# A change to a kernel

A Trainium2 kernel in Tile. Each change is traced through the code before it is run; then its result is given, and at the end why.

## The inputs

From the reference program:

~~~python
D_MODEL = 1024
BATCH = 1
SEQ = 1024
DEPTH = 2
CTX_LEN = 256
GRID_W = 64
MIX_WIDTH = D_MODEL
A_WIDTH = MIX_WIDTH // 2
A_GROUPS = 4
A_GROUP_CH = A_WIDTH // A_GROUPS
A_CHUNK = 128
NA_HEADS = 8
NA_HEAD_DIM = (MIX_WIDTH - A_WIDTH) // NA_HEADS
NA_WIDTH = NA_HEADS * NA_HEAD_DIM
NA_WIN_ROWS = 8
NA_WIN_COLS = 16
O_NA_Q = 2 * A_WIDTH
O_NA_K = O_NA_Q + NA_WIDTH
O_NA_V = O_NA_K + NA_WIDTH
AB_IN_WIDTH = O_NA_V + NA_WIDTH
FN_WIDTH = MIX_WIDTH // 2
FN_GROUPS = 4
FN_GROUP_CH = FN_WIDTH // FN_GROUPS
GLA_HEADS = 4
GLA_VAL_WIDTH = MIX_WIDTH - FN_WIDTH
GLA_KEY_WIDTH = GLA_VAL_WIDTH // 2
GLA_DK = GLA_KEY_WIDTH // GLA_HEADS
GLA_DV = GLA_VAL_WIDTH // GLA_HEADS
GLA_LOW_RANK = 16
GLA_GATE_TEMP = 16.0
GLA_CHUNK = 64
O_Q = FN_WIDTH
O_K = O_Q + GLA_KEY_WIDTH
O_V = O_K + GLA_KEY_WIDTH
O_G = O_V + GLA_VAL_WIDTH
O_A = O_G + GLA_VAL_WIDTH
CD_IN_WIDTH = O_A + 2 * GLA_LOW_RANK
FFN_HIDDEN = -(-8 * D_MODEL // (3 * 256)) * 256
ROPE_BASE = 10000.0
RMS_EPS = 1e-6
~~~

The reference program's inputs, by name, type and shape:

~~~text
x: float32 [1, 1024, 1024]
c: float32 [1, 1024]
ctx: float32 [1, 256, 1024]
c_ctx: float32 [1024]
ada_w: float32 [2, 1024, 6144]
ada_b: float32 [2, 6144]
norm_mix_w: float32 [2, 1024]
norm_ffn_w: float32 [2, 1024]
ffn_w_gate: float32 [2, 1024, 2816]
ffn_w_up: float32 [2, 1024, 2816]
ffn_w_down: float32 [2, 2816, 1024]
ab_w_in: float32 [1, 1024, 2560]
ab_w_out: float32 [1, 1024, 1024]
ab_sgu_norm_w: float32 [1, 512]
ab_sgu_w: float32 [1, 4, 128, 128]
ab_sgu_b: float32 [1, 4, 128]
ab_rel_bias: float32 [1, 8, 15, 31]
cd_w_in: float32 [1, 1024, 2080]
cd_w_out: float32 [1, 1024, 1024]
cd_decay_w_fwd: float32 [1, 16, 256]
cd_decay_b_fwd: float32 [1, 256]
cd_decay_w_bwd: float32 [1, 16, 256]
cd_decay_b_bwd: float32 [1, 256]
cd_head_norm_w: float32 [1, 128]
final_norm_w: float32 [1024]
~~~

## The kernel

This version passes the check below. Parts that the changes do not touch are left out, as marked.

~~~python
from contextlib import ExitStack
from itertools import chain
import numpy as np
import concourse.bass as bass
import concourse.tile as tile
from concourse import mybir
from concourse.masks import make_identity
from concourse._compat import with_exitstack
F32 = mybir.dt.float32
F32R = mybir.dt.float32r
I32 = mybir.dt.int32
AF = mybir.ActivationFunctionType
# ... lines 13 to 16 left out
P = 128
D = 1024
KT = D // P
T = 1024
CT = 256
TA = T + CT
# ... lines 23 to 28 left out
XBLK = [(0, 512), (512, 512)]
BLK = XBLK + [(T, CT)]
# ... lines 31 to 35 left out
def mm3(nc, out, w, x, start, stop):
    (wh, wl), (xh, xl) = w, x
    nc.tensor.matmul(out, wh, xh, start=start, stop=False)
    nc.tensor.matmul(out, wh, xl, start=False, stop=False)
    nc.tensor.matmul(out, wl, xh, start=False, stop=stop)
# ... lines 41 to 43 left out
def wslab(s, src, nk, nc_, into=None):
    w = s.wp
    raw = w.tile([P, nk, nc_], F32, name="wraw", tag="wraw", bufs=s.nraw)
    s.nc.sync.dma_start(raw, src.rearrange("(k p) n -> p k n", p=P))
    hi, lo = into or [w.tile([P, nk, nc_], F32R, name=f"w{x}", tag=f"w{x}", bufs=s.nw) for x in ("hi", "lo")]
    split(s, hi, lo, raw)
    return hi, lo
def psum(s, tag, name=None):
    if tag == "s" and s.single:
        return s.pp.tile([P, 512], F32, name=name or tag, tag="q", bufs=4)
    if tag != "s":
        return s.ps.tile([P, 512], F32, name=name or tag, tag=tag, bufs=2 if tag == "t" else 1)
    if s.half is None:
        pair = psum2(s, name)
        s.half = pair[:, 512:]
        return pair[:, :512]
    half, s.half = s.half, None
    return half
# ... lines 62 to 64 left out
def tick(s, n=1):
    for _ in range(n):
        if s.bg is not None and next(s.bg, 0) == 0:
            s.bg = None
def drain(s):
    while s.bg is not None:
        tick(s)
def gemm_t(s, w, h, out, blk):
    o, n = blk
    ws, outs = (w, out) if isinstance(w, list) else ([w], [out])
    for k in range(KT):
        for w, out in zip(ws, outs):
            mm3(s.nc, out, (w[0][:, k, :], w[1][:, k, :]),
# ... lines 78 to 93 left out
    pt = psum(s, "t", "setup")
# ... lines 95 to 106 left out
    pt = psum(s, "t", "setup")
# ... lines 108 to 120 left out
def ada(s, a, l, vecs, eng):
    nc = s.nc
    for i, m in enumerate(vecs):
# ... lines 124 to 156 left out
        else:
            for v in range(2):
                for q in range(2):
                    pt = psum(s, "mo"[q], "adat")
# ... lines 161 to 169 left out
def ada_half(s, a, l, vecs):
    nc = s.nc
    for m in vecs:
        sums = s.adap.tile([P, 2, 8], F32, name="adasum", tag="adasum", bufs=1)
        for hf in range(2):
# ... lines 175 to 187 left out
            for v in range(2):
                pt = psum(s, "mo"[v], "adat")
# ... lines 190 to 213 left out
        pt = psum(s, "s", "xt")
# ... lines 215 to 234 left out
def rstd(s, xT, blk, add=None):
# ... lines 236 to 250 left out
def norm(s, xT, hT, l, which, blk, r=None, share=False):
# ... lines 252 to 278 left out
class Sums:
# ... lines 280 to 286 left out
    def operand(self, hT, i, k):
# ... lines 288 to 291 left out
        k0, o = {1: (0, 0), 2: (4, 0), 4: (4, 512), 5: (0, 512)}[i]
        return [hT[k0 + k][x][:, o:o + 512] for x in range(2)]
# ... lines 294 to 297 left out
        self.s, self.xT, self.l, self.blk, self.acc = s, xT, l, blk, None
# ... lines 299 to 367 left out
    ws = [[], []]
# ... lines 369 to 470 left out
def quad(s, feed, xs, u, out, done, ctx=None):
# ... lines 472 to 474 left out
    def beside(w, x, half):
        for k in range(4):
            mm3(nc, pc[x], (w[0][:, k, :], w[1][:, k, :]), ctx[0](4 * half + k), k == half == 0, k == 3 and half == 1)
        if half:
            ctx[1](x, pc[x])
    def product(i):
        w = feed.take()
        ps = psum(s, "s", "qp")
        for k in range(4):
            mm3(nc, ps, (w[0][:, k, :], w[1][:, k, :]), xs(i, k), k == 0, k == 3)
        if ctx and i in (1, 2, 3):
            beside(w, *{1: (0, 0), 2: (0, 1), 3: (1, 1)}[i])
        if i in (1, 2, 5, 7):
            tick(s)
# ... lines 489 to 515 left out
class Hidden:
# ... lines 517 to 519 left out
    def tile(self, tag, bufs=1, dt=F32, n=512):
        pool = self.s.fh if tag == "hu" else self.s.fp
        return pool.tile([P, n], dt, name=tag, tag=tag, bufs=bufs)
    def gated_ctx(self, x, ps):
        self.g[2, x] = self.tile(f"gc{x}", n=CT)
# ... lines 525 to 542 left out
    def plain(self, ws, hT, y):
        nc = self.s.nc
        o, n = BLK[y]
        for mats in ((0, 1),) if y == 1 else ((0,), (1,)):
            ps = {m: [psum(self.s, "t" if y == 1 and m == 0 else "s", "pg")[:, :n] for _ in range(2)] for m in mats}
            for k in KORDER if y == 1 else range(KT):
                for m in mats:
                    for x in range(2):
                        hi, lo = ws[m][x][k // 4]
                        c = slice(k % 4 * P, k % 4 * P + P)
                        mm3(nc, ps[m][x], (hi[:, c], lo[:, c]), [h[:, o:o + n] for h in hT[k]], k == 0, k == KT - 1)
            for x in range(2):
                if 0 in mats:
                    tag = "ua" if (y, x) == (1, 0) else f"gc{x}" if y == 2 else f"g{y}{x}"
# ... lines 557 to 573 left out
def last_rows(s, w, j):
    ws = {}
    for i, c in enumerate((0, 4)):
# ... lines 577 to 580 left out
        ws[c] = [[u[:, x, :].rearrange("p (k n) -> p k n", k=4) for u in (hi, lo)] for x in range(2)]
    return ws
def down_sums(s, feed, xT, hs, l, blocks, behind=None, last=False, ws=None):
    order = [(c, y, o, n) for c in (0, 4) for y, (o, n) in enumerate(blocks)]
    if last:
        order = [(c, y, o, n) for y, (o, n) in enumerate(blocks) for c in (0, 4)]
    if behind:
        order = [(c, o // 512, o, n) for o, n in TAIL for c in (0, 4)]
    ws = ws or {}
    for i, (c, y, o, n) in enumerate(order):
# ... lines 591 to 593 left out
        for k in range(4):
            ps = psum(s, "ttmo"[k], "dn")
            for x in range(2):
                hi, lo = hs[y, x]
                mm3(s.nc, ps[:, :n], [u[:, k, :] for u in ws[c][x]], (hi[:, o2], lo[:, o2]), x == 0, x == 1)
            residual(s, xT, c + k, (o, n), ps[:, :n], l, 5)
        if c == 0:
            tick(s)
        if not behind and not last and i % len(blocks) == len(blocks) - 1:
# ... lines 603 to 605 left out
def out_proj(s, w, mix, xT, l, blocks, order, norms, behind):
    q0, nq = min(order), len(order)
    kept = {}
    todo = list(zip(blocks, ((0, 2, 4, 6), (2, 4, 6, 0), (4, 6, 0, 2))))
    steps = [(blk, k0) for blk, ks in todo for k0 in ks]
    ahead, after = {0: (0, 2, 4)}, {0: (6,), 4: (0,), 8: (2,)}
    weights = lambda k: wslab(s, w[q0 * P:(q0 + nq) * P, k * P:(k + 2) * P], nq, 2 * P)
    for i, (blk, k0) in enumerate(steps):
# ... lines 614 to 616 left out
        wh, wl = kept[k0]
        ps = [psum(s, "s", "op") for _ in range(2)]
        for part in (order[:-1], order[-1:]):
            for x in range(2):
                c = slice(x * P, (x + 1) * P)
                for q in part:
                    mm3(s.nc, ps[x][:, :n], (wh[:, q - q0, c], wl[:, q - q0, c]),
                        (mix[q][0][:, o:o + n], mix[q][1][:, o:o + n]), q == order[0], q == order[-1])
        with s.tc.high_priority(offset=400 if blk != blocks[0] else 0):
# ... lines 626 to 628 left out
            for x in range(2):
                residual(s, xT, k0 + x, blk, ps[x][:, :n], l, 2)
        for x in range(2):
            norms[blk].add(k0 + x)
        if k0 == todo[i // 4][1][-1]:
            behind(blk)
def v_slab(s, w, c0, n, extra=False):
    into = [slot(s, x, (P, KT // 2, n), F32R, name="wx") for x in range(2)] if extra else None
    lo = wslab(s, w[0:D // 2, c0:c0 + n], KT // 2, n)
    hi = wslab(s, w[D // 2:D, c0:c0 + n], KT // 2, n, into)
    return [(p[0][:, k, :], p[1][:, k, :]) for p in (lo, hi) for k in range(KT // 2)]
def gemm_v(s, h, t, w, out):
    for k in range(KT):
        sl = slice(t * P, (t + 1) * P)
        mm3(s.nc, out, (h[k][0][:, sl], h[k][1][:, sl]), w[k], k == 0, k == KT - 1)
def gmlp(s, a, hT, mixd, job, beside):
    nc = s.nc
    w = a["ab_w_in"][0]
    with ExitStack() as es:
        gp = es.enter_context(s.tc.tile_pool(name="gp", bufs=1, side="right"))
        sw = gp.tile([P, 4, P], F32, name="sw", tag="ug", bufs=2)
        nc.sync.dma_start(sw, a["ab_sgu_w"][0].rearrange("g p q -> p g q"))
        pt = psum(s, "t", "swt")
# ... lines 652 to 665 left out
        for i in range(2):
            if i == 1:
                qw = proj_w(s, a, [job])
            for t in range(nt):
# ... lines 670 to 674 left out
                tick(s, t % 2)
# ... lines 676 to 680 left out
        for i in range(2):
            for t0, tn in groups:
# ... lines 683 to 690 left out
                for g in range(2 * i, 2 * i + 2):
                    ps = psum(s, "t", "gt")
                    c = slice((g % 2) * P, (g % 2 + 1) * P)
                    mm3(nc, ps[:, :tn * P], (swh[:, g, :], swl[:, g, :]), (hi[:, :tn, c], lo[:, :tn, c]), True, True)
                    nc.scalar.activation(vs[i][t0 // 4][:, :tn, c], ps[:, :tn * P].rearrange("p (t c) -> p t c", c=P),
                                         AF.Identity, bias=s.col["sgb"][:, g:g + 1])
        for j, _ in enumerate(beside):
            tick(s, j % 4 == 0)
        for i in range(2):
            if i == 0:
                uw.append(v_slab(s, w, 256, 256))
            for t0, tn in groups:
                pts = [psum(s, "t", "ut") for _ in range(2)]
                for t in range(tn):
                    ps = psum(s, "s", "gu")
                    gemm_v(s, hT, t0 + t, uw[i], ps[:, :256])
                    u = gp.tile([P, 256], F32, name="ug", tag="ug", bufs=2)
                    nc.scalar.activation(u, ps[:, :256], AF.Gelu_apprx_tanh)
                    nc.vector.tensor_tensor(u, u, vt(i, t0 + t), ALU.mult)
                    for g, pt in enumerate(pts):
                        nc.tensor.transpose(pt[:, t * P:(t + 1) * P], u[:, g * P:(g + 1) * P], s.ident)
                    tick(s, t % 4 < 3)
                for g, pt in enumerate(pts):
                    store_split(s, mixd[2 * i + g], (t0 * P, tn * P), pt[:, :tn * P])
def store_split(s, dst, blk, src, scale=None):
    o, n = blk
    hi = s.st.tile([P, 512], F32R, name="sthi", tag="sthi", bufs=s.nst)
    lo = s.st.tile([P, 512], F32R, name="stlo", tag="stlo", bufs=s.nst)
    if scale is None:
        split(s, hi[:, :n], lo[:, :n], src)
    else:
        s.nc.scalar.mul(hi[:, :n], src, scale)
        s.nc.vector.scalar_tensor_tensor(lo[:, :n], src, scale, f32(hi[:, :n]), ALU.mult, ALU.subtract)
    s.nc.sync.dma_start(dst[0][:, o:o + n], f32(hi[:, :n]))
    s.nc.sync.dma_start(dst[1][:, o:o + n], f32(lo[:, :n]))
def dpair(s, name, shape):
    return [s.dp.tile(shape, F32, name=f"{name}_{x}") for x in "hl"]
def proj_w(s, a, jobs):
    return [wslab(s, a["ab_w_in"][0][:, c0:c0 + P], KT, P) for c0, _, _ in jobs]
def proj_t(s, a, hT, jobs, bank="s", pre=None, ws=None):
    ws = ws or proj_w(s, a, jobs)
    for b, blk in enumerate(BLK):
        if pre:
            for nxt in BLK[b + (b > 0):b + 2]:
                pre(nxt)
        for i in range(0, len(ws), 3 if bank == "s" else 1):
            j = slice(i, i + (3 if bank == "s" else 1))
            ps = [psum(s, bank, "qk") for _ in ws[j]]
            gemm_t(s, ws[j], hT, [x[:, :blk[1]] for x in ps], blk)
            for x, (_, dst, scale) in zip(ps, jobs[j]):
                store_split(s, dst, blk, x[:, :blk[1]], scale)
def values_b(s, a, hT, vd, i, bank="s"):
    nc = s.nc
    ws = v_slab(s, a["ab_w_in"][0], 2048 + 256 * i, 256)
    yield 1
    for t in range(TA // P):
        ps = psum(s, bank, "av")
        sl = slice(t * P, (t + 1) * P)
        for k in range(KT):
            mm3(nc, ps[:, :256], (hT[k][0][:, sl], hT[k][1][:, sl]), ws[k], k == 0, k == KT - 1)
            if k == 3:
                yield 1
        vt = s.st.tile([P, 4, 2, 64], F32R, name="vt", tag="sthi", bufs=s.nst)
        p4 = ps[:, :256].rearrange("p (h d) -> p h d", h=4)
        nc.scalar.copy(vt[:, :, 0, :], p4)
        nc.vector.tensor_tensor(vt[:, :, 1, :], p4, f32(vt[:, :, 0, :]), ALU.subtract)
        nc.sync.dma_start(vd[i][t], f32(vt.rearrange("p h x d -> p h (x d)")))
        yield 1
def proj_steps(s, a, hT, jobs):
    for job in jobs:
        _, dst, scale = job
        w, = proj_w(s, a, [job])
        for blk in BLK:
            o, n = blk
            ps = psum(s, "m", "qk")
            for k in range(KT):
                mm3(s.nc, ps[:, :n], (w[0][:, k, :], w[1][:, k, :]),
                    (hT[k][0][:, o:o + n], hT[k][1][:, o:o + n]), k == 0, k == KT - 1)
                if k < KT - 1 and k % (2 if n == 512 else 4) == (1 if n == 512 else 3):
# ... lines 770 to 785 stand in the diff
            sel = 0 if o < T else 1
            s.nc.vector.scalar_tensor_tensor(x[:, :n], ps[:, :n], s.mod[l][:, 16 + k, sel:sel + 1], x[:, :n],
                                             ALU.mult, ALU.add)
            s.nc.sync.dma_start(xd[k][:, o:o + n], x[:, :n])
            yield 1
def bias_rows(s, a, pool, rbd):
    rb = pool.tile([120, P], F32, name="rb")
    s.nc.gpsimd.memset(rb, 0.0)
    s.nc.sync.dma_start(rb[:, 48:79], a["ab_rel_bias"][0].rearrange("h i j -> (h i) j"))
    for h in range(NH):
        r = slice(15 * h, 15 * h + 15)
        s.nc.sync.dma_start(rbd[r], rb[r].rearrange("r (o c) -> r o c", o=1).to_broadcast([15, 64, P]))
        yield 1
def natten(s, a, hT, qd, kd, vd, rbd, beside, dst, done):
    nc = s.nc
    nt = TA // P
    with ExitStack() as es:
        ap = es.enter_context(s.tc.tile_pool(name="ap", bufs=1, side="right"))
        cmask = ap.tile([P, 64], F32, name="cmask")
        nc.sync.dma_start(cmask, a["k_cmask"])
        def load(h):
            p, r = h // 2, 64 * (h % 2)
            kk = slot(s, h % 2, dt=F32R, name="kk")
            for x in range(2):
                nc.sync.dma_start(f32(kk[64 * x:64 * x + 64, :]), kd[p][x][r:r + 64, :])
            vv = slot(s, 2 + h % 2, (P, nt, P), F32R, name="vv")
            nc.sync.dma_start(f32(vv), vd[h // 4][:, :, h % 4, :].rearrange("t p e -> p t e"))
            eb = ap.tile([P, 14, 64], F32, name="eb", tag="eb", bufs=2)
            for q in range(2):
                off = rbd[:].offset + (h * 15 + 1 - q) * 64 * P + 63
                nc.sync.dma_start(eb[64 * q:64 * q + 64], bass.AP(tensor=rbd[:].tensor, offset=off,
                                                                 ap=[[P - 1, 64], [64 * P, 14], [1, 64]]))
            return p, r, kk, vv, eb
        def masked(head):
            eb = head[-1]
            nc.vector.tensor_tensor(eb, eb, cmask.rearrange("p (o k) -> p o k", o=1)
                                    .to_broadcast([P, 14, 64]), ALU.add)
            ib = ap.tile([P, 9, 64], F32, name="ib", tag="ib", bufs=1)
            nc.gpsimd.tensor_scalar(ib, eb[:, 2:11, :], 1.0, 1.0, ALU.mult, ALU.mult)
            nc.gpsimd.memset(ib[64:128, 0, :], NEG)
            nc.gpsimd.memset(ib[0:64, 8, :], NEG)
            return *head, ib
        def scores(qq, kk, x0, xn, bias):
            sp = psum2(s, "sp")
            parts = [(0, T, CT)]
            if xn:
                parts += [(256, x0, 256), (512, x0 + 256, xn - 256)]
            for o, t0, n in parts:
                for x in range(2):
                    nc.tensor.matmul(sp[:, o:o + n], qq[:, x, :], kk[:, t0:t0 + n], start=x == 0, stop=x == 1)
            y = ap.tile([P, 832], F32, name="y", tag="y", bufs=3)
            st = ap.tile([P, 8], F32, name="sst", tag="sst", bufs=4)
            nc.vector.tensor_reduce(st[:, 0:1], sp[:, :256], AX.X, ALU.max)
            if xn:
                nc.vector.tensor_tensor_reduce(y[:, 256:256 + xn], sp[:, 256:256 + xn], bias, 1.0, -3e38,
                                               ALU.add, ALU.max, st[:, 1:2])
                nc.vector.tensor_scalar(st[:, 2:3], st[:, 0:1], st[:, 1:2], -1.0, ALU.max, ALU.mult)
                nc.scalar.activation(y[:, 256:256 + xn], y[:, 256:256 + xn], AF.Exp, bias=st[:, 2:3],
                                     accum_out=st[:, 4:5])
            else:
                nc.vector.tensor_scalar(st[:, 2:3], st[:, 0:1], -1.0, None, ALU.mult)
            nc.scalar.activation(y[:, :256], sp[:, :256], AF.Exp, bias=st[:, 2:3], accum_out=st[:, 3:4])
            if xn:
                nc.vector.tensor_tensor(st[:, 3:4], st[:, 3:4], st[:, 4:5], ALU.add)
            nc.vector.reciprocal(st[:, 5:6], st[:, 3:4])
            nc.gpsimd.tensor_scalar(y[:, :256 + xn], y[:, :256 + xn], st[:, 5:6], 1.0, ALU.mult, ALU.mult)
            return y
        def queries(b0, head):
            p, r, _, _, eb, ib = head
            qq = ap.tile([P, 2, 256], F32R, name="qq", tag="qq", bufs=QA+1)
            for x in range(2):
                for y in range(2):
                    nc.sync.dma_start(f32(qq[64 * y:64 * y + 64, x, :]),
                                      qd[p][(x + y) % 2][r:r + 64, b0 * P:(b0 + 2) * P])
            info = []
            for i in (b0, b0 + 1):
                if b0 >= T // P:
                    info.append((0, 0, None))
                else:
# ... lines 865 to 875 left out
        def turn(y, b, x0, xn, place):
# ... lines 877 to 882 left out
            for c0 in range(0, len(tiles), 4):
                grp = tiles[c0:c0 + 4]
                pt = psum(s, "t", "pt")
                for jj, (c, n, sl) in enumerate(grp):
# ... lines 887 to 898 left out
        def values(b0, head, o_ps, place):
# ... lines 900 to 909 left out
            for q, (sl, kt, ba, bz, n) in enumerate(ops):
# ... lines 911 to 923 left out
        heads = [masked(load(0))]
        pairs = [(h, b0) for h in range(NH) for b0 in range(0, nt, 2)]
        tiles = []
        def front(j):
# ... lines 928 to 930 left out
            return scores(qq[:, :, b * P:(b + 1) * P], heads[h][2], *info[b])
        o_ps = place = None
        def ask(m):
            if m < len(pairs):
                tiles.append(queries(pairs[m][1], heads[pairs[m][0]]))
# ... lines 936 to 938 left out
        tick(s, 7)
        for j in range(2 * len(pairs) + 1):
# ... lines 941 to 945 left out
            if j % 2 == 0:
                if place:
# ... lines 948 to 951 left out
                    values(pb0, heads[ph], o_ps[:, 256 * n:256 * (n + 1)], place)
# ... lines 953 to 961 left out
            if h + 1 < NH and j % 2:
                if b0 == LD0:
                    heads.append(load(h + 1))
                if b0 == 4:
                    heads[-1] = masked(heads[-1])
def cd_values(s, a, hT, vd, pre):
# ... lines 968 to 971 left out
    with ExitStack() as es:
        cv = es.enter_context(s.tc.tile_pool(name="cv", bufs=1, side="right"))
        ws = []
# ... lines 975 to 988 left out
        for t0 in range(0, nt, 4):
            ts = range(t0, min(t0 + 4, nt))
            pre(BLK[t0 // 4])
            for i in range(2):
                pss = [psum(s, "s", "va") for _ in ts]
                for k in range(KT):
                    for t, ps in zip(ts, pss):
                        sl = slice(t * P, (t + 1) * P)
                        mm3(nc, ps[:, :272], (hT[k][0][:, sl], hT[k][1][:, sl]), ws[KT * i + k],
# ... lines 998 to 1005 left out
def cd_in(s, a, hT, gl):
# ... lines 1007 to 1010 left out
    with ExitStack() as es:
        qp = es.enter_context(s.tc.tile_pool(name="qp", bufs=1, side="right"))
        def project(name, pt):
            c0 = (768 if name == "k" else 512) + P * pt
            wt = wslab(s, w[:, c0:c0 + P], KT, P)
            for o, n in BLK if name == "k" else XBLK:
# ... lines 1017 to 1058 left out
        for d, pt in pairs:
# ... lines 1060 to 1069 left out
        for d, pt in pairs:
# ... lines 1071 to 1085 left out
        ahead = [wslab(s, w[:, g * P:(g + 1) * P], KT, P) for g in range(2)]
# ... lines 1087 to 1092 left out
def gla_states(s, a, hT, gl, vd, fd, ahead):
# ... lines 1094 to 1098 left out
    with ExitStack() as es:
        gp = es.enter_context(s.tc.tile_pool(name="gs", bufs=1, side="right"))
# ... lines 1101 to 1108 left out
        def products(pt, t0, kts):
# ... lines 1110 to 1112 left out
            for d in range(2):
                kt, j0 = kts[d]
                st = sts[d][pt]
                ps = psum(s, "mo"[d], "kv")
                for j in range(2):
                    o = ps[:, :256] if t0 == NC else ps[:, 256 * j:256 * (j + 1)]
                    mm3(nc, o, (kt[0][:, j0 + j, :], kt[1][:, j0 + j, :]), (v[0][:, j, :], v[1][:, j, :]),
# ... lines 1120 to 1130 left out
        def states(pt):
# ... lines 1132 to 1151 left out
            for o, n in XBLK:
# ... lines 1153 to 1168 left out
                for j in range(0, 4, 2):
                    products(pt, o // P + j, [(kt, j) for kt in kts])
            for n in range(NC - 1):
                for d in range(2):
                    ct, nx = (n, n + 1) if d == 0 else (NC - 1 - n, NC - 2 - n)
                    st = sts[d][pt]
                    stt(st[:, nx, :], st[:, ct, :], sms[d][pt][:, 1, ct:ct + 1], st[:, nx, :], ALU.mult, ALU.add)
        states(0)
        states(1)
        for g in range(4):
            ws = ahead[g] if g < len(ahead) else wslab(s, w[:, g * P:(g + 1) * P], KT, P)
            f = [slot(s, 6 + x, (P, 8, P), F32R, "f") for x in range(2)]
            for b, (o, n) in enumerate(XBLK):
                ps = psum(s, "s", "gf")
                gemm_t(s, ws, hT, ps[:, :n], (o, n))
                src = ps.rearrange("p (i j) -> p j i", j=8)
                sl = slice(64 * b, 64 * b + 64)
                nc.scalar.copy(f[0][:, :, sl], src)
                tt(f[1][:, :, sl], src, f32(f[0][:, :, sl]), ALU.subtract)
            for x in range(2):
                nc.sync.dma_start(fd[g][x], f32(f[x]))
    return sts, sms
def gla_out(s, a, hT, gl, sts, sms, vd, gd):
    nc = s.nc
    tt, stt = nc.vector.tensor_tensor, nc.vector.scalar_tensor_tensor
    w = a["cd_w_in"][0]
    near = [slice(0, 64), slice(64, 128)]
    with ExitStack() as es:
        gp = es.enter_context(s.tc.tile_pool(name="go", bufs=1, side="right"))
        gmask = gp.tile([P, 2, 1, P], I32, name="gmask")
        nc.sync.dma_start(gmask, a["k_gmask"].rearrange("m (d o l) -> m d o l", d=2, o=1))
        rr = s.cp.tile([P, 2, 2, NC], F32, name="rr")
        bd = [gp.tile([P, 2, 2, 2, P], F32R, name=f"bd{r}") for r in range(2)]
        kz = [gp.tile([P, 2, 2, P], F32R, name=f"kz{r}") for r in range(2)]
        zero = gp.tile([P, 2, 2, P], F32, name="gzero", tag="am", bufs=1)
        nc.gpsimd.memset(zero, 0.0)
        for r in range(2):
            nc.scalar.copy(bd[r][0:64, :, :, 1, :], zero[0:64])
            nc.scalar.copy(bd[r][64:128, :, :, 0, :], zero[64:128])
            for d in range(2):
                nc.scalar.copy(kz[r][:, d, :, near[1 - d]], zero[:, 0, :, 0:64])
        def prepare(pt, t):
            ring = t % 2
            tok = slice(t * P, (t + 1) * P)
            qe = [gl["k"][pt], gl["q"][pt]]
            kh = gp.tile([P, 2, 2, P], F32R, name="kh", tag="kh", bufs=2)
            sp = gp.tile([P, 2, 2, P], F32R, name="sp", tag="sp", bufs=2)
            b, z = bd[ring], kz[ring]
            for d in range(2):
                st, sm = sts[d][pt], sms[d][pt]
                split(s, kh[:, d, 0], kh[:, d, 1], gl["b"][d][pt][:, tok])
                nc.gpsimd.tensor_scalar(z[:, d, :, near[d]], f32(kh[:, d, :, near[d]]), 1.0, 1.0, ALU.mult, ALU.mult)
                for h in range(2):
                    r = slice(64 * h, 64 * h + 64)
                    split(s, b[r, d, 0, h, :], b[r, d, 1, h, :], qe[d][r, tok])
                nc.scalar.mul(sp[:, d, 0, :], st[:, t, :], sm[:, 0, t:t + 1])
                stt(sp[:, d, 1, :], st[:, t, :], sm[:, 0, t:t + 1], f32(sp[:, d, 0, :]), ALU.mult, ALU.subtract)
            return kh, sp, b, z
        def across(t, ops, o):
            kh, sp, b, z = ops
            ap = psum(s, "mo"[t % 2], "att")
            for d in range(2):
                ad = ap[:, 256 * d:256 * (d + 1)].rearrange("p (h l) -> p h l", h=2)
                for l, ks in ((near[1 - d], kh), (near[d], z)):
                    mm3(nc, ad[:, :, l], [ks[:, d, y, :] for y in range(2)],
                        [b[:, d, y, :, l] for y in range(2)], True, True)
            for d in range(2):
                mm3(nc, o, [sp[:, d, y, :] for y in range(2)],
                    [b[:, d, y].rearrange("p h l -> p (h l)") for y in range(2)], d == 0, False)
            am = gp.tile([P, 512], F32, name="am", tag="am", bufs=1)
            by_head = lambda x: x.bitcast(I32).rearrange("p (d h l) -> p d h l", d=2, h=2)
            tt(by_head(am), by_head(ap), gmask.to_broadcast([P, 2, 2, P]), ALU.bitwise_and)
            tt(am[:, :256], am[:, :256], am[:, 256:], ALU.add)
            hl = [gp.tile([P, 256], F32R, name=f"a{x}", tag=f"a{x}", bufs=1) for x in "hl"]
            split(s, hl[0], hl[1], am[:, :256])
            return hl
        def within(t, v, hl, o):
            for h in range(2):
                hs = slice(P * h, P * (h + 1))
# ... lines 1248 to 1256 stand in the diff
                            (hT[k][0][:, o:o + n], hT[k][1][:, o:o + n]), k == 0, k == KT - 1)
                        if k == 3:
                            yield 1
                    sg = gp.tile([P, 512], F32, name="gst", tag="gst", bufs=1)
                    nc.scalar.activation(sg, ps, AF.Silu)
                    nc.sync.dma_start(gd[h][:, o:o + n], sg)
                    yield 1
        def squares(pt, t):
            for h, osb in enumerate((gl["k"][pt], gl["q"][pt])):
                sq = gp.tile([P, 256], F32, name="osq", tag="osq", bufs=1)
                nc.scalar.activation(sq, osb[:, t * P:(t + 2) * P], AF.Square)
                ss = psum(s, "mo"[h], "oss")
                for j in range(2):
                    nc.tensor.matmul(ss[:, j:j + 1], sq[:, P * j:P * (j + 1)], s.ones[:, :1], start=True, stop=True)
                nc.vector.tensor_scalar(rr[:, pt, h, t:t + 2], ss[:, :2], 1.0 / P, EPS, ALU.mult, ALU.add)
        def power(pt, half):
            r = rr[:, pt, :, half * 4:half * 4 + 4]
            nc.gpsimd.tensor_tensor(r, r, s.half_neg[:, :8].rearrange("p (h c) -> p h c", h=2), ALU.pow)
        early = [(head, (o, 256)) for head in range(2) for o in range(0, T, 256)]
        early += [None] * 4 + [(head, (o, 256)) for o in range(0, 512, 256) for head in (2, 3)]
        s.bg = gates()
        for pt in range(2):
            v = [[slot(s, 4 + 2 * hf + x, (P, 4, 256), F32R, "v") for x in range(2)] for hf in range(2)]
            for hf in range(2):
                for x in range(2):
                    nc.sync.dma_start(f32(v[hf][x]), vd[pt][x][4 * hf:4 * hf + 4].rearrange("t p e -> p t e"))
            ops, before = prepare(pt, 0), None
            for t in range(NC + 1):
                if t < NC:
                    here, ops = ops, prepare(pt, t + 1) if t + 1 < NC else None
                    o = psum(s, "t", "glo")[:, :256]
                    here = t, v, across(t, here, o), o
                if before:
                    within(*before)
# ... lines 1291 to 1297 stand in the diff
                        power(pt, 0)
                if pt and 2 * t < len(early) and early[2 * t]:
                    for i in (2 * t, 2 * t + 1):
                        gated(s, gl, gd, rr, *early[i], "s", gl["b"][i % 2][i // 2 % 2][:, T:], gl["k"][i % 2][:, T:])
            squares(pt, NC - 2)
            power(pt, 1)
        drain(s)
    return rr
def gated(s, gl, gd, r, head, blk, bank, sg, dg):
    o, n = blk
    pt, h = head // 2, head % 2
    ob = gl["kq"[h]][pt][:, o:o + n]
    s.nc.sync.dma_start(sg, gd[head][:, o:o + n])
    bc = psum(s, bank, "obc")
    spread(s, None, r[:, pt, h, o // P:(o + n) // P], bc, dg=dg)
    s.nc.vector.scalar_tensor_tensor(ob, ob, s.col["hnw"], bc[:, :n], ALU.mult, ALU.mult)
    s.nc.gpsimd.tensor_tensor(ob, ob, sg, ALU.mult)
    return ob
def gla_gate(s, gl, gd, r, mix):
    for head in range(4):
        mix[4 + head] = [hslot(s, x, 4 + head, name="mixd") for x in range(2)]
    o, n = XBLK[1]
    for head in (2, 3):
        sg, dg = [s.gc.tile([P, 512], F32, name=x, tag=x, bufs=2) for x in ("sg", "dg")]
        gated(s, gl, gd, r, head, (o, n), "mo"[head % 2], sg, dg)
    for o, n in XBLK:
        for head in range(4):
            split(s, mix[4 + head][0][:, o:o + n], mix[4 + head][1][:, o:o + n],
                  gl["kq"[head % 2]][head // 2][:, o:o + n])
def fnet(s, a, gl, fd, mix):
    nc = s.nc
    R2 = float(np.sqrt(0.5))
    add, sub = ALU.add, ALU.subtract
    with ExitStack() as es:
        fp = es.enter_context(s.tc.tile_pool(name="fn", bufs=1, side="right"))
        d1 = [fp.tile([P, 256], F32R, name=f"d1{x}") for x in range(2)]
        raw = s.wp.tile([P, 256], F32, name="d1raw", tag="wraw", bufs=s.nraw)
        nc.sync.dma_start(raw, a["k_dft"])
        split(s, d1[0], d1[1], raw)
        tw = {}
        for t0 in (0, 4, 2, 6):
            raw = s.wp.tile([P, 2, 384], F32, name="twraw", tag="wraw", bufs=s.nraw)
            nc.sync.dma_start(raw, a["k_tw"][:, t0:t0 + 2, :])
            tw[t0] = [hslot(s, x, t0 // 2, (P, 2, 384), name="tw") for x in range(2)]
            split(s, tw[t0][0], tw[t0][1], raw)
        for g in range(4):
            mix[g] = [slot(s, 2 * g + x, (P, T), F32R, "mixc") for x in range(2)]
            room = [x[:, :T] for d in range(2) for x in gl["b"][d]] if g % 2 == 0 else \
                [gl["k"][0][:, :T], gl["q"][0], gl["k"][1][:, :T], gl["q"][1]]
            ysb, av, bv = [x.rearrange("p (j n) -> p j n", j=4) for x in room[:3]]
            for t0 in (0, 4, 2, 6):
                f = [fp.tile([P, 2, P], F32R, name=f"fx{x}", tag=f"fx{x}", bufs=2) for x in range(2)]
                for x in range(2):
                    nc.sync.dma_start(f32(f[x]), fd[g][x][:, t0:t0 + 2, :])
                z = psum(s, "t", "z")
                zh = fp.tile([P, 2, 256], F32R, name="zh", tag="zh", bufs=2)
                zl = fp.tile([P, 2, 256], F32R, name="zl", tag="zl", bufs=2)
                for i in range(2):
                    mm3(nc, z[:, 256 * i:256 * (i + 1)], (f[0][:, i, :], f[1][:, i, :]), d1, True, True)
                split(s, zh.rearrange("p i n -> p (i n)"), zl.rearrange("p i n -> p (i n)"), z)
                y = psum(s, "s", "y")
                for i in range(2):
                    for c, m0 in ((0, 128), (1, 0)):
                        mm3(nc, y[:, 256 * i:256 * (i + 1)],
                            (zh[:, i, P * c:P * (c + 1)], zl[:, i, P * c:P * (c + 1)]),
                            [tw[t0][x][:, i, m0:m0 + 256] for x in range(2)], c == 0, c == 1)
                y3 = y.rearrange("p (i n) -> p i n", i=2)
                if t0 < 4:
                    nc.scalar.copy(ysb[:, t0:t0 + 2, :], y3)
                else:
                    j = slice(t0 - 4, t0 - 2)
                    nc.vector.tensor_tensor(av[:, j, :], ysb[:, j, :], y3, add)
                    nc.vector.tensor_tensor(bv[:, j, :], ysb[:, j, :], y3, sub)
                tick(s, 2)
            x = room[3].rearrange("p (k n) -> p k n", k=8)
            w = fp.tile([P, 6, P], F32, name="wo", tag="wo", bufs=1)
            tt = nc.vector.tensor_tensor
            re, im = slice(0, P), slice(P, 256)
            tt(w[:, 0:2, :], av[:, 0:2, re], av[:, 2:4, re], add)
# ... lines 1377 to 1391 left out
            for o, n in XBLK:
                split(s, mix[g][0][:, o:o + n], mix[g][1][:, o:o + n], xf[:, o:o + n])
def final(s, fp, a, xT, out):
# ... lines 1395 to 1398 left out
    def behind(blocks):
        for o, n in blocks:
# ... lines 1401 to 1429 left out
def alloc_hc(s):
    return [tuple(Cols(m, cslot(s, x, k)) for x, m in enumerate(pair)) for k, pair in enumerate(alloc_h(s))]
# ... lines 1432 to 1439 left out
def spill(s, xT, xd):
    for k in range(KT):
        s.nc.sync.dma_start(xd[k], xT[k])
def load_x1(s, xT, xd, blocks):
    for o, n in blocks:
        for k in range(KT):
            s.nc.sync.dma_start(xT[k][:, o:o + n], xd[k][:, o:o + n])
def load_hidden(s, hd, i):
    hs = {}
    for x in range(2):
# ... lines 1450 to 1453 left out
        for y, (o, n) in enumerate(XBLK):
# ... lines 1455 to 1463 left out
def load_mix(s, mix, mixd, ks):
    for k in ks:
        for dst, src in zip(mix[k], mixd[k]):
# ... lines 1467 to 1469 left out
def body(ctx, tc, a, out, dbg=None):
# ... lines 1471 to 1481 left out
    xd = [[s.dp.tile([P, TA], F32, name=f"xd{l}{k}") for k in range(KT)] for l in range(2)]
    mixd = [dpair(s, f"mixd{k}", [P, TA]) for k in range(KT)]
    def dump(name, tiles, n=TA):
        if dbg and name in dbg:
            for k, t in enumerate(tiles):
                nc.sync.dma_start(dbg[name][k * P:(k + 1) * P, :n], t[:, :n])
    s.ps = pool("ps", space=PSUM)
    pps = ctx.enter_context(ExitStack())
    s.pp = pps.enter_context(P_("pp", space=PSUM))
    s.half = s.bg = None
# ... lines 1492 to 1494 left out
    with P_("hc", side="left") as s.hc:
# ... lines 1496 to 1500 left out
        with ExitStack() as es:
# ... lines 1502 to 1505 left out
            with R("ld") as ld, R("np0") as s.np_:
# ... lines 1507 to 1509 left out
                s.bg = ada(s, a, 0, [1, 0], "pe")
                xin, r = [], {}
                for i in range(TA // P):
                    xin.append(load_x(s, a, i))
                    tick(s)
# ... lines 1515 to 1520 left out
                tick(s, 3)
# ... lines 1522 to 1526 left out
                spill(s, xT, xd[0])
            with R("ad") as s.adap:
                s.nada = 2
                rbd = s.dp.tile([120, 64, P], F32, name="rbd")
                def prepare():
                    rows = bias_rows(s, a, s.adap, rbd)
                    for i, _ in enumerate(ada(s, a, 0, [2, 3, 4], "dve")):
# ... lines 1534 to 1536 left out
                s.bg = prepare()
# ... lines 1538 to 1540 left out
        mix = hT
        with ExitStack() as es:
            s.st = es.enter_context(R("st"))
            def others():
# ... lines 1545 to 1548 left out
                for k_ in range(4):
                    load_mix(s, mix, mixd, [k_])
                    yield 1
                done()
                yield from half_out(s, a["ab_w_out"][0], 0, mix, 0, xd[0], BLK, s.st, "stlo", s.nst)
            s.bg, s.steps = others(), 0.0
            def beside():
                s.steps += 1.4
                while s.steps >= 1:
                    s.steps -= 1
                    tick(s)
            ready, waiting, direct = [], [], {}
            def dst(p, x, r, c):
                if direct.setdefault(p, bool(ready)):
                    return f32(mix[4 + p][x][r:r + 64, c:c + 256])
                return mixd[4 + p][x][r:r + 64, c:c + 256]
            def done(h=None):
                if h is not None and h % 2 and not direct[h // 2]:
                    waiting.append(4 + h // 2)
                if ready:
                    load_mix(s, mix, mixd, waiting)
# ... lines 1570 to 1573 left out
        s.nbanks = "mo"
        xT = alloc_x(s)
        load_x1(s, xT, xd[0], BLK)
        dump("m0h", [f32(h[0].x) for h in mix], T)
        dump("m0l", [f32(h[1].x) for h in mix], T)
        wg, wu, wd = a["ffn_w_gate"][0], a["ffn_w_up"][0], a["ffn_w_down"][0]
        hd = [dpair(s, f"hd{j}", [P, TA]) for j in range(HT)]
        with ExitStack() as es:
            place = lambda i, k: slot(s, k if i == 6 else 4 + k, (P, 2, 512), F32R, name="sums")
            S = Sums(es.enter_context(P_("sp0", side="left")), place)
            eps, nps0 = es.enter_context(ExitStack()), es.enter_context(ExitStack())
            ep = eps.enter_context(P_("ep0", side="left"))
            s.np_ = nps0.enter_context(P_("np0f", side="left"))
            N = {blk: Norm(s, xT, 0, blk) for blk in BLK}
            ws = []
            def behind(blk):
                if blk == BLK[0]:
                    norm_first(s, N[blk], hT, S)
                    ws.append(early_weights(s, lambda i: ep.tile([P, 2, 512], F32R, name=f"e{i}"), wg))
                elif blk == BLK[2]:
                    norm_ctx(s, N[blk], hT)
                else:
                    spill(s, xT, xd[0])
            out_proj(s, a["ab_w_out"][0], mix, xT, 0, [BLK[0], BLK[2], BLK[1]], [4, 5, 6, 7], N, behind)
            dump("x1", xT)
            single_banks(s, pps)
            wps.close()
            s.wp = wps.enter_context(R("wpf"))
            fps = es.enter_context(ExitStack())
            s.fp = fps.enter_context(R("fpf"))
            pairs = range(2, HT, 2)
            jobs = [whole(wu, 0)] + [quarters(w, j, True) for j in pairs for w in (wg, wu)]
            order = [HT - 2] + list(range(0, HT - 2, 2))
            feed = Feed(s, jobs + [rows(wd, j) for j in order[:-1]])
            ws.append(feed_whole(feed))
            xs = lambda i, k: S.operand(hT, i, k)
            ctx_ = lambda k: [h[:, T:TA] for h in hT[k]]
            H = Hidden(s, ctx_, hd[0:2])
            sums, rest = norm_second(s, N[BLK[1]], hT, S)
            for y in (0, 2, 1):
                H.plain(ws, hT, y)
            sums()
            rest()
            nps0.close()
            eps.close()
            s.fh = fps.enter_context(R("fhf"))
            s.adap = fps.enter_context(R("ad1"))
            s.bg = chain(ada_half(s, a, 0, [5]), ada_half(s, a, 1, range(6)))
            H.keep_all()
            for j in pairs:
                H = Hidden(s, ctx_, hd[j:j + 2] if j < HT - 2 else None)
                H.gate(feed, xs)
                H.up(feed, xs)
            xT = alloc_x(s)
            load_x1(s, xT, xd[0], BLK)
            hs = {HT - 2: H.h}
            for i, j in enumerate(order[:-1]):
                for n in (0, 1, 2) if i == 0 else (i + 2,):
                    if 0 < n < len(order):
                        hs[order[n]] = load_hidden(s, hd[order[n]:order[n] + 2], n % 4)
                down_sums(s, feed, xT, hs[j], 0, BLK)
            ws = last_rows(s, wd, j := order[-1])
            drain(s)
            acol(s, 1, 0)
            acol(s, 1, 1)
            fps.close()
            wps.close()
            s.wp = wps.enter_context(R("wp"))
            double_banks(s, pps)
            down_sums(s, None, xT, hs[j], 0, BLK, last=True, ws=ws)
        dump("x2", xT)
        spill(s, xT, xd[1])
        s.np_ = nps.enter_context(P_("np2", side="left"))
        hT = alloc_hc(s)
        fd = [dpair(s, f"fd{g}", [P, 8, P]) for g in range(4)]
        vd = [dpair(s, f"gvd{i}", [TA // P, P, 256]) for i in range(2)]
        gd = [s.dp.tile([P, T], F32, name=f"gd{h}") for h in range(4)]
        cd_values(s, a, hT, vd, norms(s, xT, hT, 1, 0))
        nps.close()
        gls = ctx.enter_context(ExitStack())
        glp = gls.enter_context(R("gl"))
        gl = {"q": [glp.tile([P, T], F32, name=f"q{p}") for p in range(2)],
              "k": [glp.tile([P, TA], F32, name=f"k{p}") for p in range(2)],
              "b": [[glp.tile([P, TA], F32, name=f"b{d}{p}") for p in range(2)] for d in range(2)]}
        ahead = cd_in(s, a, hT, gl)
    st, sms = gla_states(s, a, hT, gl, vd, fd, ahead)
    r = gla_out(s, a, hT, gl, st, sms, vd, gd)
# ... lines 1661 to 1667 stand in the diff
    xT = alloc_x1(s)
    load_x1(s, xT, xd[1], XBLK)
    hT = mix
    dump("m1h", [f32(h[0]) for h in mix], T)
    dump("m1l", [f32(h[1]) for h in mix], T)
    sps = ctx.enter_context(ExitStack())
    wg, wu, wd = a["ffn_w_gate"][1], a["ffn_w_up"][1], a["ffn_w_down"][1]
    sp = sps.enter_context(P_("sp", side="left"))
    place = lambda i, k: sp.tile([P, 2, 512], F32R, name="sums", tag=f"{i}{k}", bufs=1)
    S = Sums(sp, place)
    nps = ctx.enter_context(ExitStack())
    s.np_ = nps.enter_context(P_("np3", side="left"))
    N = {blk: Norm(s, xT, 1, blk) for blk in XBLK}
    ws = []
    def behind(blk):
        if blk == XBLK[0]:
            norm_first(s, N[blk], hT, S)
            ws.append(early_weights(s, lambda i: place(7, i), wg))
    out_proj(s, a["cd_w_out"][0], mix, xT, 1, XBLK, [0, 1, 2, 3], N, behind)
    wps.close()
    single_banks(s, pps)
    s.wp, s.fp = pool("wp2", side="right"), pool("fp2", side="right")
    jobs = [whole(wu, 0)]
    for j in range(2, HT, 2):
        jobs += [quarters(wg, j), rows(wd, j - 2), quarters(wu, j)]
    feed = Feed(s, jobs + [rows(wd, HT - 2)])
    ws.append(feed_whole(feed))
    H = Hidden(s)
    sums, rest = norm_second(s, N[XBLK[1]], hT, S)
    H.plain(ws, hT, 0)
    H.plain(ws, hT, 1)
    dump("x3", xT, T)
    sums()
    rest()
    nps.close()
    s.fh = pool("fp3", side="right")
    H.keep_all()
    xs = lambda i, k: S.operand(hT, i, k)
    for j in range(2, HT, 2):
        last, H = H, Hidden(s)
        H.gate(feed, xs)
        down_sums(s, feed, xT, last.h, 1, XBLK)
        H.up(feed, xs)
    sps.close()
    down_sums(s, feed, xT, H.h, 1, XBLK, final(s, pool("fin", side="left"), a, xT, out))
    dump("x4", xT, T)
_INS = ["x", "c", "ctx", "c_ctx", "ada_w", "ada_b", "norm_mix_w", "norm_ffn_w", "ffn_w_gate", "ffn_w_up",
        "ffn_w_down", "ab_w_in", "ab_w_out", "ab_sgu_norm_w", "ab_sgu_w", "ab_sgu_b", "ab_rel_bias", "cd_w_in",
        "cd_w_out", "cd_decay_w_fwd", "cd_decay_b_fwd", "cd_decay_w_bwd", "cd_decay_b_bwd", "cd_head_norm_w",
        "final_norm_w"]
_OUTS = [((1, T, D), "float32")]
def constants():
    c = {}
    col = np.arange(64)
    cs = np.clip(col - 8, 0, 48)
    keep = (col[None] >= cs[:, None]) & (col[None] < cs[:, None] + 16)
    c["k_cmask"] = np.tile(np.where(keep, 0, NEG).astype(np.float32), (2, 1))
    sm = np.ones((2, TA), np.float32)
    sm[0, 0:T:P] = 0
    sm[0, T] = 0
    sm[1, P - 1:T:P] = 0
    sm[1, TA - 1] = 0
    c["k_smask"] = sm
    p = np.arange(P) % 64
    inv = (np.float32(10000.0) ** (-np.arange(16, dtype=np.float32) / np.float32(16))).astype(np.float32)
    t = np.arange(T)
    pos = np.where((p < 32)[:, None], t[None] // 64, t[None] % 64).astype(np.float32)
    ang = (pos * inv[p % 16][:, None]).astype(np.float32)
    sign = np.where(p % 32 < 16, -1.0, 1.0)[:, None]
    c["k_cos"] = np.cos(ang).astype(np.float32)
    c["k_sin"] = (np.sin(ang.astype(np.float64)) * sign).astype(np.float32)
    m, l = np.arange(P)[:, None], np.arange(P)[None]
    c["k_gmask"] = -np.concatenate([l >= m, l <= m], 1).astype(np.int32)
    i = np.arange(P)
    th = 2 * np.pi * ((i[:, None] * i[None]) % P) / P
    sc = 1 / np.sqrt(float(T * P))
    c["k_dft"] = (np.concatenate([np.cos(th), -np.sin(th)], 1) * sc).astype(np.float32)
    t0 = np.arange(8)[None, :, None]
    th = 2 * np.pi * (((8 * i[:, None, None] + t0) * i[None, None]) % T) / T
# ... lines 1747 to 1765 left out
~~~

## The check

Each version is built for the chip and then run in the instruction-level simulator with its race detector on. The run must end, and the outputs must be finite and agree with the reference within bounds. A version can fail by a data race, a semaphore race, a deadlock, NaN or inf, wrong values, a read of memory that it has not written, or a refusal by the build. The simulator fills memory that was never written with NaN and refuses most reads of bytes that still belong to an earlier tile. Tile gives a tile its slot at its first write; tiles of one tag take their slots in the order in which the code first writes them, while other ready work may be reordered; a deadlock over slots is found when the kernel is built.

## Change 1, to the kernel above

~~~diff
--- before.py
+++ after.py
@@ -770,16 +770,16 @@
                     yield 1
             store_split(s, dst, blk, ps[:, :n], scale)
             yield 1
-def half_out(s, w, l, mix, q0, xd, blocks, pool, tag, bufs):
-    for k in range(KT):
-        ws = wslab(s, w[q0 * P:(q0 + 4) * P, k * P:(k + 1) * P], 4, P)
-        for blk in blocks:
-            o, n = blk
-            ps = psum(s, "m", "ho")
+def half_out(s, w, l, mix, q0, xd, blocks, pool, tag, bufs, group=1, banks="m"):
+    for k0 in range(0, KT, group):
+        ws = [wslab(s, w[q0 * P:(q0 + 4) * P, k * P:(k + 1) * P], 4, P) for k in range(k0, k0 + group)]
+        for i, (blk, x_) in enumerate((b, x) for b in blocks for x in range(group)):
+            k, (o, n) = k0 + x_, blk
+            ps = psum(s, banks[i % len(banks)], "ho")
             x = pool.tile([P, 512], F32, name="xs", tag=tag, bufs=bufs)
             s.nc.sync.dma_start(x[:, :n], xd[k][:, o:o + n])
             for q in range(4):
-                mm3(s.nc, ps[:, :n], (ws[0][:, q, :], ws[1][:, q, :]),
+                mm3(s.nc, ps[:, :n], (ws[x_][0][:, q, :], ws[x_][1][:, q, :]),
                     (mix[q0 + q][0][:, o:o + n], mix[q0 + q][1][:, o:o + n]), q == 0, q == 3)
                 if q == 1 and n == 512:
                     yield 1
@@ -1248,9 +1248,10 @@
                 mm3(nc, o[:, hs], [v[t // 4][y][:, t % 4, hs] for y in range(2)], (hl[0][:, hs], hl[1][:, hs]),
                     False, h == 1)
         def gates():
-            for h in range(4):
-                ws = wslab(s, w[:, 1536 + h * P:1536 + (h + 1) * P], KT, P)
-                for o, n in XBLK:
+            for heads in ((0,), (1,), (2, 3)):
+                slabs = {h: wslab(s, w[:, 1536 + h * P:1536 + (h + 1) * P], KT, P) for h in heads}
+                for (o, n), h in ((b, h) for b in XBLK for h in heads):
+                    ws = slabs[h]
                     ps = psum(s, "s", "gg")
                     for k in range(KT):
                         mm3(nc, ps, (ws[0][:, k, :], ws[1][:, k, :]),
@@ -1291,7 +1292,8 @@
                     for h, osb in enumerate((gl["k"][pt], gl["q"][pt])):
                         nc.scalar.copy(osb[:, (t - 1) * P:t * P], before[3][:, P * h:P * (h + 1)])
                 before = here
-                tick(s)
+                if t not in ((4,), (1, 3, 6))[pt]:
+                    tick(s)
                 if t > 2 and t % 2:
                     squares(pt, t - 3)
                     if t == 5:
@@ -1661,7 +1663,8 @@
     mix = [None] * KT
     with P_("gc", side="left") as s.gc:
         gla_gate(s, gl, gd, r, mix)
-        s.bg = half_out(s, a["cd_w_out"][0], 1, mix, 4, xd[1], XBLK, s.gc, "sg", 2)
+        s.bg = half_out(s, a["cd_w_out"][0], 1, mix, 4, xd[1], XBLK, s.gc, "sg", 2, 2, "mo")
+        tick(s)
         fnet(s, a, gl, fd, mix)
         drain(s)
     gls.close()
~~~

### Trace

1. The diff, hunk by hunk.
 - `half_out`: new `group=1, banks="m"`. It loads `group` slabs (tags `whi`/`wlo`/`wraw`) and walks (block, slab) pairs, with PSUM tag `banks[i % len(banks)]`, an `xs` tile, and `xd[k]` in DRAM.
 - `gates`: heads grouped as (0), (1), (2, 3). Two slabs are live for the last group, and heads 2 and 3 alternate per block. It touches PSUM "s", tag `gst`, and `gd[h]`.
 - `gla_out` loop: `tick(s)` is skipped at t=4 for pt=0, and at t=1, 3, 6 for pt=1.
 - Tail: `half_out` is called with group 2 and banks "mo" on tag "sg", with one `tick(s)` before `fnet`.

2. `half_out`, old caller. `half_out(s, a["ab_w_out"][0], 0, mix, 0, xd[0], BLK, s.st, "stlo", s.nst)` gives group 1. Then `k0` is 0..7, `x_` is 0, `k = k0`, and the tag is "m" always. The order of instructions and yields is the former one. The inner `x` of the generator expression has its own scope, so the tile `x` is not disturbed.

3. `half_out`, new caller.
 - k0=0: slabs for k=0 and 1. The pairs are i=0 (block 0, k 0, "m"), i=1 (block 0, k 1, "o"), i=2 (block 512, k 0, "m"), i=3 (block 512, k 1, "o").
 - A middle trip, k0=4, i=3: k=5, columns 512..1023, bank "o", weights `ws[1]`, the slab of columns 5*128..6*128.
 - The last trip, k0=6, i=3: k=7.
 - The residual line uses `s.mod[l][:, 16 + k, ...]` and `xd[k]`, and this `k` is the pair's. The sixteen (k, block) pairs are each done once.

4. Do banks "m" and "o" collide with another user? `psum` gives both one buffer in `s.ps`. The user before is `gated(..., "mo"[head % 2], sg, dg)` in `gla_gate`, which is over in program order. `fnet` asks only for "t" and "s". Each tile is its own bank, each accumulation runs q=0 to q=3 inside one item, and no second group opens in that bank meanwhile. The Trainium skill's warning that a second `first_mm` clears a bank's bits therefore has no case here.

5. Does the tick before `fnet` read something not yet written? Up to its first yield it loads two slabs, takes `xs`, loads `xd[1][0]`, and multiplies `mix[4]` and `mix[5]`. Those come from `gla_gate`: `mix[4 + head] = ...` and its `split` over both XBLK blocks. `xd[1]` was filled by `spill(s, xT, xd[1])`. `fnet` puts `tw` in `hslot(s, x, t0 // 2)`, indices 0..3, while `mix[4..7]` use indices 4..7 of the same helper. The body of `hslot` is left out; the indices are as before the change, and the same lifetimes already overlapped.

6. Tag "sg", 2 buffers of [P, 512] fp32, is used by heads 2 and 3 in `gla_gate` and then by `xs`. Each item stores its `xs` before the next takes one, so two slots suffice. Yields: 16 items of 2 make 32, against 1 + 4*4*2 = 33 ticks. The generator ends inside `fnet`, and `drain` covers any difference.

7. Do two slabs at once fit in `nw`? The line that sets `nw` is left out. However, `ahead = [wslab(s, w[:, g * P:(g + 1) * P], KT, P) for g in range(2)]` holds two full slabs in these tags until `gla_states` uses them, from the same `wp`. This suggests at least two slots, at 4 KiB per tile, the size `gates` needs, but does not prove them. In `gates`, slabs 2 and 3 replace those of heads 0 and 1, whose four items are finished by then. In `half_out` the next pair follows the old pair's last matmul. `wraw` is freed by each `split`, so slabs loaded one after the other need one slot, and no cycle forms.

8. `gates` against its reader: is `gd` written in code order before `gated` reads it? Each item yields after k=3 and after its store, so n ticks complete n//2 items. The order is (0,b0), (0,b1), (1,b0), (1,b1), (2,b0), (3,b0), (2,b1), (3,b1).
 - pt=0: t runs 0..8 less t=4, 8 ticks, 4 items.
 - pt=1, t=0: tick 9, item 5 open. `early[0:2]` reads head 0, complete. t=1..3 read the rest of heads 0 and 1, complete.
 - t=4..5: indices 8..11 are None.
 - t=6: ticks at t=0, 2, 4, 5 make 12 in all, so 6 items are done. `early[12:14]` reads (2, columns 0..255) and (3, columns 0..255), both inside b0. Items 5 and 6 are exactly those.
 - t=7: tick 13; columns 256..511 of heads 2 and 3, still b0.
 - Under the old head order the sixth item would have been (2,b1), and head 3 would have been missing. The regrouping supplies it.

9. The rest of heads 2 and 3: t=8 makes tick 14, completing item 7. Item 8 runs in `drain(s)` before `return rr`, and `gla_gate` reads `XBLK[1]` after that. `drain` also puts the last `hT` reads ahead of the `mixd` tiles. The `rr` values needed at t=6 come from `power(pt, 0)` at t=5, above the `gated` call.

10. PSUM "s" pairs: can a gate left open over a skipped tick block the slots? `psum2` is left out; two pair buffers are assumed, matching the four `q` banks that replace them.
 - Even parity at entry: item 5 is C first half at t=0. The obc tiles are C second half and D first half, then at t=1 D second half and E first half. E takes D's slot, as both D halves have been read by their `scalar_tensor_tensor`. At t=2 item 5 closes and C is free for F.
 - Odd parity: item 5 is C second half; t=0 uses D, t=1 uses E after D, t=2 closes C.
 - At t=3 no gate is open. Item 6 opens at t=4 and closes at t=5, with no `gated` call in between. At t=7 item 7 opens, with two obc tiles following before t=8 closes it, at most one further pair.
 
 No allocation needs a pair whose closing instruction depends on it. The two halves are separate banks, so an open gate and an obc do not share bits.

11. `gst` has one buffer and is stored before the next item. No semaphore is handled by hand, and the diff adds only operand forms that the old lines already used.

12. Weighing: no fault was found. The riskiest new access is the read of `gd[3][:, 0:256]` at pt=1, t=6, which has no spare tick; the line `for (o, n), h in ((b, h) for b in XBLK for h in heads)` makes it item 6, done at tick 12. The remaining doubt is the left-out slot counts, for which `ahead` stands as evidence. The forecast is that the version passes.

Verdict before the run: it passes the check (chance of passing: 90 in 100).

### Result

The version passed the check. It also gave the right result on a Trainium2 chip.

## Why change 1 passed

A near version produced NaN or inf:

~~~text
NonfiniteError: gd3_16488 has 32768 nan elements, 100%
~~~

From that version to this one:

~~~diff
--- before.py
+++ after.py
@@ -1249,7 +1249,8 @@
                     False, h == 1)
         def gates():
-            for h in range(4):
-                ws = wslab(s, w[:, 1536 + h * P:1536 + (h + 1) * P], KT, P)
-                for o, n in XBLK:
+            for heads in ((0,), (1,), (2, 3)):
+                slabs = {h: wslab(s, w[:, 1536 + h * P:1536 + (h + 1) * P], KT, P) for h in heads}
+                for (o, n), h in ((b, h) for b in XBLK for h in heads):
+                    ws = slabs[h]
                     ps = psum(s, "s", "gg")
                     for k in range(KT):
~~~

The tightest place is the read of `gd[3][:, 0:256]` in `gated` at pt=1, t=6. Each gate item takes two yields. With `if t not in ((4,), (1, 3, 6))[pt]`, pt=0 gives 8 ticks and pt=1 gives 4 more at t=0, 2, 4, 5. That makes 12 ticks, so six items are stored by then. `early[12]` and `early[13]` read heads 2 and 3, columns 0 to 255, in that same trip.

The line `for (o, n), h in ((b, h) for b in XBLK for h in heads)` makes items 5 and 6 the first blocks of heads 2 and 3, so both are stored, with no tick to spare.

The near version keeps `for h in range(4)`. Its sixth item is head 2's second block, and head 3's first block is item 7, stored only at tick 14. Its message names gd3 with 32768 NaN elements, 100%, which is 128 by 256: one whole `gated` read of head 3, likely the one at t=6.

The rule is that simulated memory never written holds NaN, and the order of writing comes from the code. The kernel before the change used head order too, but its unconditional `tick(s)` gave 16 ticks by t=6, so all eight items were done.

The trace in hindsight. Step 8 decided it: it counted 12 ticks and six items at pt=1, t=6, and said that under the old head order "head 3 would have been missing". The near run shows exactly that. Step 10 assumed two "s" pair buffers because `psum2` is left out, step 7 inferred the slab slots because the line setting `nw` is left out, and step 5 relied on the unseen `hslot`; step 4 could see only part of `fnet`. The pass settles in the simulator that none of these deadlocks, races or gives a wrong value, and the chip run gave the right result.

To carry over. When a change removes ticks from a loop that drives a background generator, count the items stored at each reader's trip; if a trip reads several heads, check that the generator's order stores those blocks first.
